# A change to a kernel

A Trainium2 kernel in Tile. Each change is traced through the code before it is run; then its result is given, and at the end why.

## The inputs

From the reference program:

~~~python
D_MODEL = 1024
BATCH = 1
SEQ = 256
DEPTH = 2
CTX_LEN = 256
GRID_W = 64
HEAD_DIM = 64
ROPE_BASE = 10000.0
Q_BLOCK = 128
EPS = 1e-6
N_MOD = 9
N_BRANCH = 4
BRANCH_W = D_MODEL // 2
A_Q_HEADS = BRANCH_W // HEAD_DIM
A_KV_HEADS = 2
A_GROUP = A_Q_HEADS // A_KV_HEADS
B_CH = BRANCH_W
CONV_W = 31
C_HEADS = BRANCH_W // (2 * HEAD_DIM)
C_V_DIM = 2 * HEAD_DIM
D_GROUPS = 4
D_GROUP_CH = BRANCH_W // D_GROUPS
D_FF = 256 * ((8 * D_MODEL // 3 + 255) // 256)
ATTN_SCALE = HEAD_DIM ** -0.5
IN_SIZES = (A_Q_HEADS * HEAD_DIM, A_KV_HEADS * HEAD_DIM, A_KV_HEADS * HEAD_DIM,
            2 * B_CH,
            C_HEADS * 2 * HEAD_DIM, C_HEADS * 2 * HEAD_DIM, C_HEADS * C_V_DIM,
            D_GROUPS * D_GROUP_CH,
            N_BRANCH * D_MODEL)
IN_COLS = sum(IN_SIZES)
kernel_name = 'hybrid_prefix_dit_block'
_drawn_inputs = setup_inputs
def setup_inputs(seed: int = 0) -> dict:
    key = jax.random.key(seed)
    ks = jax.random.split(key, 21)
    def nrm(k, shape, scale):
        return jax.random.normal(k, shape, jnp.float32) * scale
    return {
        'x': nrm(ks[0], (BATCH, SEQ, D_MODEL), 1.0),
        'c': nrm(ks[1], (BATCH, D_MODEL), 1.0),
        'ctx': nrm(ks[2], (BATCH, CTX_LEN, D_MODEL), 1.0),
        'c_ctx': nrm(ks[3], (D_MODEL,), 1.0),
        'ada_w': nrm(ks[4], (DEPTH, D_MODEL, N_MOD * D_MODEL), 0.5 * D_MODEL ** -0.5),
        'ada_b': nrm(ks[5], (DEPTH, N_MOD * D_MODEL), 0.01),
        'norm_g': 1.0 + nrm(ks[6], (DEPTH, 3, D_MODEL), 0.02),
        'ffn_w1': nrm(ks[7], (DEPTH, 2, D_MODEL, D_FF), D_MODEL ** -0.5),
        'ffn_w3': nrm(ks[8], (DEPTH, 2, D_MODEL, D_FF), D_MODEL ** -0.5),
        'ffn_w2': nrm(ks[9], (DEPTH, 2, D_FF, D_MODEL), D_FF ** -0.5),
        'w_in': nrm(ks[10], (DEPTH, D_MODEL, IN_COLS), D_MODEL ** -0.5),
        'qk_norm_a': 1.0 + nrm(ks[11], (DEPTH, 2, HEAD_DIM), 0.02),
        'conv_w': nrm(ks[12], (DEPTH, CONV_W, B_CH), CONV_W ** -0.5),
        'conv_b': nrm(ks[13], (DEPTH, B_CH), 0.01),
        'conv_ln_g': 1.0 + nrm(ks[14], (DEPTH, B_CH), 0.02),
        'conv_ln_b': nrm(ks[15], (DEPTH, B_CH), 0.01),
        'diff_lam': nrm(ks[16], (DEPTH, 4, HEAD_DIM), 0.1),
        'diff_subln_g': 1.0 + nrm(ks[17], (DEPTH, C_V_DIM), 0.02),
        'w_branch': nrm(ks[18], (DEPTH, N_BRANCH, BRANCH_W, D_MODEL), BRANCH_W ** -0.5),
        'w_out': nrm(ks[19], (DEPTH, D_MODEL, D_MODEL), D_MODEL ** -0.5),
        'final_g': 1.0 + nrm(ks[20], (D_MODEL,), 0.02),
    }
def setup_inputs(seed=0):
    import zlib
    import numpy as np
    out = dict(_drawn_inputs(seed))
    spreads = {}
    factors = {'ada_b': 3.831,
     'norm_g': 6.366,
     'qk_norm_a': 8.0,
     'conv_b': 30.493,
     'conv_ln_g': 31.728,
     'conv_ln_b': 60.013,
     'diff_lam': 3.535,
     'diff_subln_g': 27.154,
     'final_g': 8.793}
    for name, (base, spread) in spreads.items():
        noise = np.random.default_rng([zlib.crc32(name.encode()), seed]).standard_normal(out[name].shape)
        drawn = base * np.exp(spread * noise) if base else spread * noise
        out[name] = jnp.asarray(drawn.astype(out[name].dtype))
    for name, factor in factors.items():
        out[name] = (out[name] * factor).astype(out[name].dtype)
    return out
~~~

## The kernel

This version passes the check below. Parts that the changes do not touch are left out, as marked.

~~~python
import math
from contextlib import ExitStack, nullcontext
import numpy as np
import concourse.bacc as bacc
import concourse.bass as bass
import concourse.tile as tile
from concourse import mybir
from concourse.bass_utils import run_bass_kernel_spmd
F32 = mybir.dt.float32
F32R = mybir.dt.float32r
AF = mybir.ActivationFunctionType
ALU = mybir.AluOpType
AX = mybir.AxisListType
E = mybir.EngineType
PSUM = bass.MemoryType.PSUM
L, D, FF = 2, 1024, 2816
DB, FB = D // 128, FF // 128
T = 256
EPS = 1e-6
A_Q, A_K, A_V, B_A, B_G, C_Q, C_K, C_V, D_U, GATE = (
    0, 512, 640, 768, 1280, 1792, 2304, 2816, 3328, 3840)
TAPS = 31
PAD = 15
LAT, CTX, ALL = slice(0, T), slice(T, 2 * T), slice(0, 2 * T)
# ... lines 25 to 31 stand in the diff
    for _n, _w in (("ada_b", 72), ("norm_g", 24), ("conv_w", 4 * TAPS), ("conv_b", 4), ("ln_g", 4),
                   ("ln_b", 4), ("qk_g", 2), ("sub_g", 1)):
        SMALL[_n, _l] = (_at, _w)
        _at += _w
SMALL["final_g"] = (_at, 8)
SMALL["cond"] = (_at + 8, 16)
# ... lines 38 to 45 stand in the diff
EARLY = CONSTS["cos"][0]
def constants():
    out = np.zeros((128, N_CONST), np.float32)
    def put(name, a):
        o, w = CONSTS[name]
        out[:, o:o + w] = a
    put("ones", np.ones((128, 128)))
    put("ident", np.eye(128))
    t = np.arange(T)
    inv = 10000.0 ** (-np.arange(0, 32, 2) / 32)
    row, col = (t // 64)[:, None] * inv, (t % 64)[:, None] * inv
    ang = np.tile(np.concatenate([row, row, col, col], axis=1).T, (2, 1))
    sign = np.where((np.arange(128) % 32) < 16, -1.0, 1.0)[:, None]
    put("cos", np.cos(ang))
    put("sin", np.sin(ang) * sign)
# ... lines 61 to 74 stand in the diff
def spread(main, *sides):
    total, at = sum(c for c, _ in main), 0.0
    done = [0] * len(sides)
    for c, step in main:
        step()
        at += c
        for i, side in enumerate(sides):
            upto = min(len(side), int(len(side) * at / total + 1e-6))
            for f in side[done[i]:upto]:
                f()
            done[i] = upto
def stepped(steps, costs):
    return [(c, lambda: next(steps)) for c in costs]
def both(t):
    return t[:, 0], t[:, 1]
class Chunk:
    def __init__(self, hi, lo):
        self.hi, self.lo = hi, lo
    def __getitem__(self, k):
        return self.hi[:, k], self.lo[:, k]
    def wide(self, k):
        return tuple(t[:, k:k + 4].rearrange("p a b -> p (a b)") for t in (self.hi, self.lo))
class Build:
# ... lines 98 to 100 left out
        self.after = self.region = None
# ... lines 102 to 105 left out
        self.wp = pool("wp", bufs=3)
        self.tmp = pool("tmp", bufs=2)
        self.ps = pool("ps", bufs=1, space=PSUM)
# ... lines 109 to 126 left out
    def cst(self, name):
        o, w = CONSTS[name]
        return self.const[:, o:o + w] if o < EARLY else self.late[:, o - EARLY:o - EARLY + w]
    def temp(self, name, n=512):
        return self.tmp.tile([128, n], F32, tag="t", name=name, bufs=4)
    def held(self, name, n=512):
        return self.tmp.tile([128, n], F32, tag="held", name=name, bufs=2)
    def acc(self, name):
        return self.ps.tile([128, 512], F32, tag="acc", name=name, bufs=2)
    def pair(self, name):
        return self.ps.tile([128, 512], F32, tag="pair", name=name, bufs=2)
    def aux(self, name):
        return self.ps.tile([128, 512], F32, tag="aux", name=name, bufs=4)
    def raw(self, desc, pool=None, tag="raw", bufs=3, soon=True):
# ... lines 141 to 146 left out
    def cut(self, r, low="vector", pool=None, bufs=3, into=None):
        i = len(self.order)
        with self.tc.high_priority():
            if into is None:
                hi, lo = ((pool or self.wp).tile([128, 8, 128], F32R, tag=n, name=f"{n}{i}", bufs=bufs) for n in ("hi", "lo"))
            else:
                hi, lo = (t.rearrange("p (a b) -> p a b", a=8) for t in into)
            hv, lv = (t.rearrange("p a b -> p (a b)") for t in (hi, lo))
            self.nc.scalar.activation(out=hv, in_=r, func=AF.Copy)
            getattr(self.nc, low).tensor_tensor(out=lv, in0=r, in1=hv.bitcast(F32), op=ALU.subtract)
        return Chunk(hi, lo)
    def chunk(self, desc):
        return self.cut(self.raw(desc))
    def columns(self, name, idx, cols):
        return [(name, idx, np.arange(128 * k, 128 * k + 128), cols) for k in range(8)]
    def column(self, name, idx, cols):
        return self.chunk(self.columns(name, idx, cols))
    def mm3(self, out, w, x, start, stop):
        mm = self.nc.tensor.matmul
        mm(out, w[0], x[0], start=start, stop=False)
        mm(out, w[0], x[1], start=False, stop=False)
        mm(out, w[1], x[0], start=False, stop=stop)
    def mm_pair(self, out, w, k, start, stop):
        mm = self.nc.tensor.matmul
        mm(out, w[0], self.nh[:, k], start=start, stop=False)
        mm(out[:, CTX], w[1], self.nh[:, k, LAT], start=False, stop=stop)
    def mm_ahead(self, out, w, k):
        mm = self.nc.tensor.matmul
        x = self.ahead_h[:, k, 0:T + 2]
        mm(out[:, 0:T + 2], w[0], x, start=k == 0, stop=False)
        mm(out[:, LAT], w[0], self.nl[:, k, CTX], start=False, stop=False)
        mm(out[:, 0:T + 2], w[1], x, start=False, stop=k == DB - 1)
    def split(self, hi, lo, src, scale=1.0):
        nc = self.nc
        nc.scalar.activation(out=hi, in_=src, func=AF.Copy, scale=scale)
        if scale == 1.0:
            nc.vector.tensor_tensor(out=lo, in0=src, in1=hi.bitcast(F32), op=ALU.subtract)
        else:
            nc.vector.scalar_tensor_tensor(out=lo, in0=src, scalar=scale, in1=hi.bitcast(F32), op0=ALU.mult,
                                           op1=ALU.subtract)
    def n(self, k, cols):
        return self.nh[:, k, cols], self.nl[:, k, cols]
    def start(self, pool):
        nc, d = self.nc, self.d
        first = [(f"p{n}_{i}", f"ffn_w{n}", i) for i in (0, 1) for n in (1, 3)]
        raw, columns, ready, banks = [], [], [], {}
        def load_group(gi):
            i = len(self.order)
            rows = [(np.arange(128 * k, 128 * k + 128),
# ... lines 196 to 202 left out
        def load_column():
            _, name, i = first[len(columns)]
# ... lines 205 to 234 left out
                nc.tensor.matmul(spin[:, 0:128], self.cst("ones") if w is None else w,
                                 self.cst("ident") if x is None else x, start=True, stop=True)
# ... lines 237 to 256 left out
            ready.append(Chunk(*(pool.tile([128, 8, 128], F32R, tag=n, name=f"{n}f{i}", bufs=4) for n in ("hi", "lo"))))
# ... lines 258 to 315 left out
    def ada(self, l, m, pool):
        nc = self.nc
        raw, st, ahead = [], {}, 4
# ... lines 319 to 322 left out
        def step(k):
            if k == 0:
                st["ps"] = self.aux(f"ada{l}{m}")
            for g in range(4):
                nc.tensor.matmul(st["ps"][32 * g:32 * g + 32, 0:256], self.st[:, k, :], raw[k][:, 256 * g:256 * g + 256],
                                 start=k == 0, stop=k == DB - 1)
            if k + ahead < DB:
                load(k + ahead)
# ... lines 331 to 337 left out
    def ada_rows(self, l, ms, cond, products):
        nc = self.nc
        nc.sync.dma_start(out=cond, in_=self.cond)
        def step(m, b):
            r = self.raw([("ada_w.T", (l,), m * D + 128 * b + np.arange(128), np.arange(D))])
            for s in range(2):
                nc.vector.scalar_tensor_tensor(out=products[:, s], in0=r, scalar=1.0, in1=cond[:, s], op0=ALU.mult,
                                               op1=ALU.mult, accum_out=self.mod[l][:, m * DB + b, s:s + 1])
            if b == DB - 1:
                self.modulated(l, m, self.mod[l][:, m * DB:(m + 1) * DB, :])
        return [lambda m=m, b=b: step(m, b) for m in ms for b in range(DB)]
    def modulated(self, l, m, x, blocks=slice(0, DB)):
# ... lines 350 to 352 left out
        wide = lambda a: a[:, blocks].unsqueeze(2).broadcast_to([128, n, 2])
# ... lines 354 to 373 left out
        ps = self.aux(f"{name}_ps")
# ... lines 375 to 377 left out
            nc.tensor.transpose(ps[:, 128 * i:128 * i + 128], x[:, 128 * i:128 * i + 128], self.cst("ident"))
# ... lines 379 to 385 left out
        def turn(ps=ps):
            for i in range(nt):
                nc.tensor.transpose(ps[:, 128 * i:128 * i + 128], w[:, 128 * i:128 * i + 128], self.cst("ident"))
            return ps[:, 0:n]
        return turn
    def norm_parts(self, l, which, s, r, pooled=()):
# ... lines 392 to 398 left out
        def start(b):
            t[b] = self.temp(f"nt{b}", T)
            scale, shift = mods(b)
# ... lines 402 to 420 left out
    def norm(self, l, which, s, r):
        pooled = (3, 6)
        start, high, low = self.norm_parts(l, which, s, r, pooled)
        def step(i):
            if i - 2 in pooled:
                low(i - 2)
            if i < DB:
                start(i)
            if 0 <= i - 1 < DB:
                high(i - 1)
            if i >= 2 and i - 2 not in pooled:
                low(i - 2)
# ... lines 433 to 457 left out
    def close(self, l, m, last, block, n, x, w, h0s, closing, ready=(), early=0):
# ... lines 459 to 475 left out
        split = lambda low="vector": self.first.append(self.cut(raws.pop(0), low))
# ... lines 477 to 488 left out
        steps = self.norm(l2, which, 0, r)
# ... lines 490 to 501 left out
        self.after, self.level = self.context(l2, which, split, len(raws)), not early
    def close_alone(self, l, m, last, block, n, x, h0s, closing, ready):
# ... lines 504 to 511 left out
        split = lambda: self.first.append(self.cut(raws.pop(0)))
        split()
        for b in last:
# ... lines 515 to 517 left out
            add = self.epilogue(l, m, b, p, LAT, h0s.get(b))
# ... lines 519 to 556 left out
    def ahead(self, l, which, b, between=lambda: None):
        i = 3 * which * DB + b
        scale, h, hi = self.mod[l][:, i + DB, 0:1], self.h[:, b, LAT], self.ahead_h[:, b, 0:T]
# ... lines 560 to 566 left out
        hi, lo = (self.ahead_h[:, :, T + c] for c in (0, 1))
        self.nc.scalar.activation(out=hi, in_=v, func=AF.Copy)
        self.nc.vector.tensor_tensor(out=lo, in0=v, in1=hi.bitcast(F32), op=ALU.subtract)
    def context(self, l, which, split, more):
# ... lines 571 to 575 left out
        def norm():
# ... lines 577 to 654 left out
    def ffn_last(self, l, j):
        nc = self.nc
        with self.tc.tile_pool(name=f"ffn{l}{j}", bufs=1) as pool:
# ... lines 658 to 705 left out
                    nc.tensor.transpose(p[:, 128 * b:128 * b + 128], block(b), self.cst("ident"))
# ... lines 707 to 723 left out
            acc = {(t, f): self.aux(f"y{t}{f}") for t in range(2) for f in range(2)}
            chunks = {}
            def chunk(k):
                raw = self.raw([("ffn_w2", (l, j), np.arange(128 * k, 128 * k + 128), np.arange(128 * b, 128 * b + 128))
                                for b in range(DB)])
                kept = both(pool.tile([128, 2, D], F32R, name=f"w2_{k}")) if FB - late <= k < FB - 3 else None
                chunks[k] = self.cut(raw, into=kept)
            def down(k, t, f):
                wh, wl = chunks[k].wide(4 * f)
                xh, xl = (g[:, k, 128 * t:128 * t + 128] for g in (gh, gl))
                p = acc[t, f]
# ... lines 735 to 739 left out
            def residual(t, c, i):
                f = c.start // 512
                y, p = ht[t][:, c], acc[t, f][:, c.start - 512 * f:c.stop - 512 * f]
                v = self.temp(f"v{t}{i}", c.stop - c.start)
                nc.vector.tensor_tensor(out=v, in0=p, in1=gate[:, c], op=ALU.mult)
                nc.vector.tensor_tensor(out=y, in0=v, in1=y, op=ALU.add)
                nc.scalar.activation(out=v, in_=y, func=AF.Square, accum_out=sums[:, 4 * t + i:4 * t + i + 1])
            def factor(t, n):
                r = root[:, t:t + 1]
                nc.vector.tensor_reduce(out=r, in_=sums[:, 4 * t:4 * t + n], axis=AX.X, op=ALU.add)
                nc.scalar.activation(out=r, in_=r, func=AF.Sqrt, scale=1.0 / D, bias=self.eps)
# ... lines 751 to 754 left out
            cut = lambda f, n=512: slice(512 * f, 512 * f + n)
            for k in range(FB - late):
                chunk(k)
# ... lines 758 to 760 left out
            for k in range(FB - late, FB):
                chunk(k)
# ... lines 763 to 778 left out
            quarters = (slice(512, 768), slice(768, 1024))
            for i, c in enumerate(quarters):
                residual(1, c, 1 + i)
            r = factor(1, 3)
            nc.scalar.activation(out=early_gain, in_=early_gain, func=AF.Copy, scale=r)
# ... lines 784 to 787 left out
    def lambdas(self):
        nc = self.nc
        raw, prod = self.temp("lamraw", 512), self.temp("lamprod", 256)
# ... lines 791 to 794 left out
        for l, lam in enumerate(self.lam):
            init = lambda_init(l)
            nc.vector.tensor_reduce(out=lam[:, 0:2], in_=pv[:, 2 * l:2 * l + 2], axis=AX.X, op=ALU.add)
            nc.scalar.activation(out=lam[:, 0:2], in_=lam[:, 0:2], func=AF.Exp)
            nc.vector.tensor_tensor(out=lam[:, 2:3], in0=lam[:, 1:2], in1=lam[:, 0:1], op=ALU.subtract)
            nc.vector.tensor_scalar(out=lam[:, 2:3], in0=lam[:, 2:3], scalar1=-init, scalar2=None, op0=ALU.add)
            nc.vector.tensor_scalar(out=lam[:, 3:4], in0=self.sm("sub_g", l), scalar1=1.0 - init, scalar2=None,
                                    op0=ALU.mult)
    def mixing_first(self, l):
        return [self.columns("w_in", (l,), np.arange(c, c + 128)) for c in (A_K, A_V, B_G)]
    def mixing(self, l, closing):
        nc = self.nc
        S = 2 if l == 0 else 1
        streams = (0, 1)[:S]
        w = T * S
        cols = slice(0, w)
        with self.tc.tile_pool(name=f"mix{l}", bufs=2) as mp:
            tl = lambda tag, name, bufs, shape=(128, 512), dt=F32: mp.tile(list(shape), dt, tag=tag, name=name,
                                                                            bufs=bufs)
            bank = [self.acc]
            early = {"ak": self.pair("ak"), "av": self.pair("av"), "bg0": self.acc("bg0")}
            self.late = mp.tile([128, N_CONST - EARLY], F32, name="late", bufs=1)
            self.halves(list(early.values()), (512, 512, w))
            nc.sync.dma_start(out=self.late, in_=self.d["late"])
            z = [self.h[:, m, cols] for m in range(DB)] if S == 2 else [[self.h[:, 2 * t + f] for f in (0, 1)] for t in (0, 1)]
            self.park(cols)
            y = {}
            def y_tiles(br, i):
                if (br, i) not in y:
                    y[br, i] = (tl("yh", f"yh{br}{i}", 8, (128, w), F32R), tl("yl", f"yl{br}{i}", 8, (128, w), F32R))
                return y[br, i]
            def win(base, n, name, columns=None):
                if name in early:
                    return early[name]
                wk = self.column("w_in", (l,), np.arange(base, base + 128) if columns is None else columns)
                p = bank[0](name)
# ... lines 831 to 836 stand in the diff
            conv_out = [tl(f"cv{i}", f"cv{i}", 1, (128, S, T)) for i in range(4)]
            pads, half = {}, {}
            def b_gate(i):
                p = win(B_G + 128 * i, w, f"bg{i}")
                half[i] = self.temp(f"bth{i}")
                nc.scalar.activation(out=half[i][:, 0:w], in_=p[:, 0:w], func=AF.Tanh, scale=0.5)
            def b_value(i):
                p = win(B_A + 128 * i, w, f"ba{i}")
                yp = tl("yp", f"yp{i}", 2, (128, S, T + 2 * PAD))
                nc.gpsimd.memset(yp[:, :, 0:PAD], 0.0)
                nc.gpsimd.memset(yp[:, :, PAD + T:], 0.0)
                nc.vector.scalar_tensor_tensor(out=yp[:, :, PAD:PAD + T],
                                               in0=half[i][:, 0:w].rearrange("p (s t) -> p s t", t=T), scalar=1.0,
                                               in1=p[:, 0:w].rearrange("p (s t) -> p s t", t=T),
                                               op0=ALU.add, op1=ALU.mult)
                pads[i] = yp
            def taps(i, k0, k1):
                o, yp = conv_out[i], pads[i]
                for k in range(k0, k1):
                    x, wk = yp[:, :, k:k + T], cw[:, i, k:k + 1]
                    if k == 0:
                        nc.vector.tensor_scalar(out=o, in0=x, scalar1=wk, scalar2=self.sm("conv_b", l)[:, i:i + 1],
                                                op0=ALU.mult, op1=ALU.add)
                    else:
                        nc.vector.scalar_tensor_tensor(out=o, in0=x, scalar=wk, in1=o, op0=ALU.mult, op1=ALU.add)
            cn = {}
            def conv_sum():
                s = cn["sum"] = tl("yp", "cs", 2, (128, S, T + 2 * PAD))[:, :, 0:T]
                nc.vector.tensor_tensor(out=s, in0=conv_out[0], in1=conv_out[1], op=ALU.add)
                for i in (2, 3):
                    nc.vector.tensor_tensor(out=s, in0=s, in1=conv_out[i], op=ALU.add)
            def conv_mean():
                o = [t.rearrange("p s t -> p (s t)") for t in conv_out]
                ps = self.aux("cmean")
                nc.tensor.matmul(ps[:, 0:w].rearrange("p (s t) -> p s t", t=T), self.cst("ones"), cn["sum"], start=True,
                                 stop=True)
                s2 = self.held("cs2")
                for i in range(4):
                    nc.vector.scalar_tensor_tensor(out=o[i], in0=ps[:, 0:w], scalar=-1.0 / 512, in1=o[i],
                                                   op0=ALU.mult, op1=ALU.add)
                    if i == 0:
                        nc.scalar.activation(out=s2[:, 0:w], in_=o[i], func=AF.Square)
                    else:
                        q = self.temp(f"csq{i}")
                        nc.scalar.activation(out=q[:, 0:w], in_=o[i], func=AF.Square)
                        nc.vector.tensor_tensor(out=s2[:, 0:w], in0=s2[:, 0:w], in1=q[:, 0:w], op=ALU.add)
                cn["s2"] = s2
            def conv_rstd():
                cn["r"] = self.rstd(cn["s2"][:, 0:w], w, 512, f"cln{l}")
            def conv_turn():
                cn["r"] = cn["r"]()
            def conv_norm(i):
                o = conv_out[i].rearrange("p s t -> p (s t)")
                nc.vector.tensor_tensor(out=o, in0=o, in1=cn["r"], op=ALU.mult)
                nc.gpsimd.tensor_scalar(out=o, in0=o, scalar1=self.sm("ln_g", l)[:, i:i + 1],
                                        scalar2=self.sm("ln_b", l)[:, i:i + 1], op0=ALU.mult, op1=ALU.add)
                t = self.temp(f"cth{i}")
                nc.scalar.activation(out=t[:, 0:w], in_=o, func=AF.Tanh, scale=0.5)
# ... lines 895 to 935 stand in the diff
                nc.vector.tensor_tensor(out=t[:, LAT], in0=t[:, LAT], in1=self.cst("cos"), op=ALU.mult)
                nc.vector.tensor_tensor(out=rot, in0=rot, in1=self.cst("sin"), op=ALU.mult)
                nc.vector.tensor_tensor(out=t[:, LAT], in0=t[:, LAT], in1=rot, op=ALU.add)
            HALF = ((slice(0, 64), slice(64, 128)), (slice(64, 128), slice(0, 64)))
            def stack_q(t, n, name):
                out = []
                for a, (own, other) in enumerate(HALF):
                    sq = tl("sq", f"{name}{a}", 4, (128, w), F32R)
                    nc.scalar.activation(out=sq[own, 0:n], in_=t[own, 0:n], func=AF.Copy)
                    nc.vector.tensor_tensor(out=sq[other, 0:n], in0=t[own, 0:n], in1=sq[own, 0:n].bitcast(F32),
                                            op=ALU.subtract)
                    out.append(sq)
                return out
            def stack_k(t, name):
                out = []
                for a, (own, other) in enumerate(HALF):
                    kh, kl = both(tl("kk", f"{name}{a}", 3, (128, 2, 512), F32R))
                    for dst in (own, other):
                        nc.scalar.activation(out=kh[dst], in_=t[own], func=AF.Copy)
                    nc.vector.tensor_tensor(out=kl[own], in0=t[own], in1=kh[own].bitcast(F32), op=ALU.subtract)
                    if S == 2:
                        nc.vector.tensor_copy(out=kl[other], in_=kl[own].bitcast(F32))
                    else:
                        nc.scalar.activation(out=kl[other], in_=kl[own].bitcast(F32), func=AF.Copy)
                    out.append((kh, kl))
                return out
            def qk_normed(p, n, g, name):
                t, s = self.held(f"{name}t"), self.temp(f"{name}s")
                nc.scalar.activation(out=t[:, 0:n], in_=p[:, 0:n], func=AF.Copy)
# ... lines 965 to 972 left out
            def scores(sq, kt, qt, name):
                keys = ALL if qt < 2 else CTX
                nk = keys.stop - keys.start
                qs = slice(128 * qt, 128 * qt + 128)
                p = self.aux(f"s{name}")
                nc.tensor.matmul(p[:, 0:nk], sq[:, qs], kt[0][:, keys], start=True, stop=False)
                nc.tensor.matmul(p[:, 0:nk], sq[:, qs], kt[1][:, keys], start=False, stop=True)
                st = tl("stat", f"st{name}", 4, (128, 16))[:, 0:2]
                nc.vector.tensor_reduce(out=st[:, 0:1], in_=p[:, 0:nk], axis=AX.X, op=ALU.max, negate=True)
                e = tl("e", f"e{name}", 4)
# ... lines 983 to 986 left out
            def scaled(e, nk, by):
                nc.scalar.activation(out=e[:, 0:nk], in_=e[:, 0:nk], func=AF.Copy, scale=by)
            def turned(e, nk, name):
                p = self.aux(f"tp{name}")
                for k in range(nk // 128):
                    nc.tensor.transpose(p[:, 128 * k:128 * k + 128], e[:, 128 * k:128 * k + 128], self.cst("ident"))
                t = tl("pt", f"pt{name}", 4)
                nc.scalar.activation(out=t[:, 0:nk], in_=p[:, 0:nk], func=AF.Copy)
                return t
            va = tl("va", "va", 1, (128, 4, 128))
            qg = tl("qg", "qg", 1, (128, 64))[:, 0:1]
            nc.vector.tensor_scalar(out=qg, in0=self.sm("qk_g", l)[:, 0:1], scalar1=0.125, scalar2=None, op0=ALU.mult)
            ak, aq, ae, at = [], {}, {}, {}
            def a_k():
                turn = qk_normed(win(A_K, 512, "ak"), 512, self.sm("qk_g", l)[:, 1:2], f"ak{l}")
                return lambda: ak.extend(stack_k(turn(), "ak"))
            def a_v():
                p = win(A_V, 512, "av")
                t = self.temp("avt")
                nc.scalar.activation(out=t, in_=p, func=AF.Copy)
                tp = self.aux("avp")
                for k in range(4):
                    nc.tensor.transpose(tp[:, 128 * k:128 * k + 128], t[:, 128 * k:128 * k + 128], self.cst("ident"))
                nc.scalar.activation(out=va.rearrange("p a b -> p (a b)"), in_=tp, func=AF.Copy)
            def a_q(j):
                aq[j] = qk_normed(win(None, w, f"aq{j}", a_cols(j)), w, qg, f"aq{l}{j}")
            def a_q_turn(j):
# ... lines 1014 to 1021 left out
            def a_values(j, qt):
                yh, yl = y_tiles(0, j)
                o = self.aux(f"ao{j}{qt}")
# ... lines 1025 to 1029 left out
                qs = slice(128 * qt, 128 * qt + 128)
                self.split(yh[:, qs], yl[:, qs], o[:, 0:128])
            vc = tl("vc", "vc", 1, (128, 4, 512))
            lam = self.lam[l]
            cvp, cq, ck, ce, ct, co, cr = [], {}, {}, {}, {}, {}, {}
            def c_v(k2):
                if k2 == 0:
                    cvp.extend([self.acc("cv0"), self.acc("cv1"), self.pair("cv2"), self.pair("cv3")])
                ch = self.chunk([("w_in", (l,), np.arange(128 * k, 128 * k + 128),
                                  np.arange(C_V + 128 * m, C_V + 128 * m + 128)) for k in (k2, k2 + 1) for m in range(4)])
                for k in (k2, k2 + 1):
                    wh, wl = ch.wide(4 * (k - k2))
                    for t in range(4):
                        nh, nl = self.n(k, slice(128 * t, 128 * t + 128))
# ... lines 1044 to 1046 left out
                if k2 == DB - 2:
                    for t in range(4):
                        nc.scalar.activation(out=vc[:, t], in_=cvp[t], func=AF.Copy)
            def c_q(h):
                p = win(C_Q + 128 * h, w, f"cq{h}")
                t = self.held(f"cqt{h}")
                nc.scalar.activation(out=t[:, 0:w], in_=p[:, 0:w], func=AF.Copy, scale=0.125)
                rope(t)
                cq[h] = stack_q(t, w, f"cq{h}")
            def c_k(h):
                p = win(C_K + 128 * h, 512, f"ck{h}")
                t = self.held(f"ckt{h}")
                nc.scalar.activation(out=t, in_=p, func=AF.Copy)
                rope(t)
                ck[h] = stack_k(t, f"ck{h}")
            def c_scores(h, qt):
# ... lines 1063 to 1066 left out
                nc.vector.scalar_tensor_tensor(out=e0[:, 0:nk], in0=e0[:, 0:nk], scalar=s0[:, 1:2], in1=e1[:, 0:nk],
                                               op0=ALU.mult, op1=ALU.add)
                ce[h, qt] = e0, nk
            def c_turn(h, qt):
                ct[h, qt] = turned(*ce[h, qt], f"c{h}{qt}")
            def c_values(h, qt):
                s = qt // 2
                if qt == 0:
                    co[h] = self.held(f"oc{h}")
                oc = co[h]
                n, k0 = (4, 0) if s == 0 else (2, 2)
                o = self.aux(f"co{h}{qt}")
# ... lines 1079 to 1081 left out
                nc.scalar.activation(out=oc[:, 128 * qt:128 * qt + 128], in_=o[:, 0:128], func=AF.Copy)
            def c_norm(h, qt):
                if qt == 2 * S - 1:
                    oc, q = co[h], self.temp(f"oq{h}")
                    nc.scalar.activation(out=q[:, 0:w], in_=oc[:, 0:w], func=AF.Square)
                    cr[h] = self.rstd(q[:, 0:w], w, 128, f"cs{l}{h}")
            def c_out(h, qt):
                if qt == 2 * S - 1:
                    oc = co[h][:, 0:w]
                    nc.vector.scalar_tensor_tensor(out=oc, in0=oc, scalar=lam[:, 3:4], in1=cr[h](), op0=ALU.mult,
                                                   op1=ALU.mult)
                    self.split(*y_tiles(2, h), oc)
            gates = {}
            def gate(br, m):
                p = win(GATE + br * D + 128 * m, w, f"g{br}{m}")
# ... lines 1097 to 1103 stand in the diff
                    p = self.pair(f"b{br}{m}")
                    for k in range(4):
                        self.mm3(p[:, 0:w], ch[(m - m2) * 4 + k], y[br, k], k == 0, k == 3)
                    t = z[m] if first else self.temp(f"bt{br}{m}", w)
                    nc.vector.scalar_tensor_tensor(out=t, in0=gates[br, m], scalar=1.0, in1=p[:, 0:w], op0=ALU.add,
                                                   op1=ALU.mult)
                    if not first:
                        (nc.vector if br == 1 and m == DB - 1 else nc.gpsimd).tensor_tensor(out=z[m], in0=t, in1=z[m],
                                                                                           op=ALU.add)
            def finish(ms):
                for m in ms:
                    self.split(self.nh[:, m, cols], self.nl[:, m, cols], z[m], 0.5)
            def merge(br, first=False, last=False):
                out = [(8, lambda m=m: gate(br, m)) for m in range(3)]
                for m2 in range(0, DB, 2):
                    out.append((8, lambda m2=m2: branch(br, m2, first)))
                    out += [(8, lambda m=m: gate(br, m)) for m in (m2 + 3, m2 + 4) if m < DB]
# ... lines 1121 to 1132 stand in the diff
                c = GATE + br * D + 512 * f
                ch = self.chunk([("w_in", (l,), np.arange(128 * k, 128 * k + 128), np.arange(c + 128 * m, c + 128 * m + 128))
                                 for k in (k2, k2 + 1) for m in range(4)])
                for t, p in enumerate(gates[br, f]):
                    for k in (k2, k2 + 1):
                        mm3_rows(p, self.n(k, rows_of(t)), ch.wide(4 * (k - k2)), k == 0, k == DB - 1)
                if k2 == DB - 2:
                    for t, p in enumerate(gates[br, f]):
# ... lines 1141 to 1147 stand in the diff
                for t in (0, 1):
                    p = self.pair(f"b{br}{f}{t}")
                    for k in range(4):
                        mm3_rows(p, [v[:, rows_of(t)] for v in y[br, k]], ch[k // 2].wide(4 * (k % 2)), k == 0, k == 3)
                    o = z[t][f] if first else self.temp(f"bt{br}{f}{t}")
                    nc.vector.scalar_tensor_tensor(out=o, in0=gates[br, f][t], scalar=1.0, in1=p, op0=ALU.add, op1=ALU.mult)
                    if not first:
                        (nc.vector if br == 1 and f == 1 else nc.gpsimd).tensor_tensor(out=z[t][f], in0=o, in1=z[t][f],
                                                                                        op=ALU.add)
            def merge_rows(br, first=False):
                out = []
                for f in (0, 1):
                    out += [(8, lambda f=f, k2=k2: gate_rows(br, f, k2)) for k2 in range(0, DB, 2)]
                    out.append((16, lambda f=f: branch_rows(br, f, first)))
                return out
            def turn_rows(m2):
                p = self.aux(f"zt{m2}")
                v = p.rearrange("p (m t) -> p m t", m=2)
                for m in (m2, m2 + 1):
                    for t in (0, 1):
                        nc.tensor.transpose(v[:, m - m2, rows_of(t)], z[t][m // 4][:, 128 * (m % 4):128 * (m % 4) + 128],
                                            self.cst("ident"))
                self.split(self.nh[:, m2:m2 + 2, LAT], self.nl[:, m2:m2 + 2, LAT], v, 0.5)
            h0, columns = {}, {}
            last = tuple(range(DB - 1 - S, DB))
            def block(b, k):
                if b not in columns:
                    columns[b] = self.column("w_out", (l,), np.arange(128 * b, 128 * b + 128))
                return columns[b][k]
            def fetch(b):
                h0[b] = tl("pt", f"h0{b}", 4)
# ... lines 1179 to 1183 left out
            def two_out():
                for b in (0, 1):
                    fetch(b)
                half = [self.project(l, 5, b, block, DB, mixed, w, h0[b], per=6) for b in (0, 1)]
                for _ in (0, 1):
                    for steps in half:
                        next(steps)
            pairs = [(j, qt) for j in range(4) for qt in range(2 * S)]
            n = len(pairs)
            def lagged(stages, extra):
                side = []
                lag = max(d for d, _ in stages)
                for i in range(n + lag):
                    side += extra.get(i, [])
                    for d, f in stages:
                        if 0 <= i - d < n:
                            side.append(lambda f=f, a=pairs[i - d]: f(*a))
# ... lines 1201 to 1207 stand in the diff
            nconv = len(conv) // 4
            conv_tail = [conv_sum, conv_mean, conv_rstd, conv_turn] + [lambda i=i: conv_norm(i) for i in range(4)]
            turn = a_k()
            a_v()
            b_gate(0)
            b_value(0)
            turn()
            for k in range(0, DB, 2):
                c_v(k)
            a_q(0)
# ... lines 1218 to 1245 stand in the diff
            def cut_first(i):
                if i == 0:
                    into = both(tl("vc", "first0", 1, (128, 2, D), F32R))
                else:
                    into = [tl("kk", f"first{i}{c}", 3, (128, 2, 512), F32R).rearrange("p a b -> p (a b)") for c in (0, 1)]
                ready.append(self.cut(self.raw(closing[2][i]), into=into))
            if S == 2:
                main = merge(1, last=True)
                main.append((16, two_out))
                main += [(8, lambda b=b: out_proj(b)) for b in range(2, last[0])]
                main[-2:-2] = [(0, lambda: cut_first(0))]
                main.append((0, lambda: cut_first(1)))
                spread(main)
# ... lines 1259 to 1261 left out
            else:
                self.ahead_h = tl("ahead", "ahead", 1, (128, DB, T + 64), F32R)
                self.ahead_shift(1, 2)
                ada = self.ada(1, 8, mp)
                main = [f for _, f in merge(1)]
                between = {2: ada[0:2], 4: [lambda: cut_first(0)], 6: ada[2:4], 8: [lambda: turn_rows(0), lambda: turn_rows(2)],
                           9: [lambda: cut_first(1)]}
                for i, f in enumerate(main):
                    for g in between.get(i, ()):
# ... lines 1271 to 1276 left out
                half = [self.project(l, 5, b, block, DB, mixed, w, h0[b], per=4) for b in (0, 1)]
# ... lines 1278 to 1303 left out
def small_params(a):
    out = np.zeros((128, N_SMALL), np.float32)
    def put(key, v):
        o, w = SMALL[key]
        out[:, o:o + w] = v
    fm = lambda v: v.reshape(-1, 128).T
    for l in range(L):
        put(("ada_b", l), fm(a["ada_b"][l]))
        put(("norm_g", l), fm(a["norm_g"][l].reshape(-1)))
        put(("conv_w", l), a["conv_w"][l].reshape(TAPS, 4, 128).transpose(2, 1, 0).reshape(128, -1))
        put(("conv_b", l), fm(a["conv_b"][l]))
        put(("ln_g", l), fm(a["conv_ln_g"][l]))
        put(("ln_b", l), fm(a["conv_ln_b"][l]))
        put(("qk_g", l), np.concatenate([a["qk_norm_a"][l], a["qk_norm_a"][l]], axis=1).T)
        put(("sub_g", l), a["diff_subln_g"][l][:, None])
    put("final_g", fm(a["final_g"]))
    put("cond", np.stack([a["c"][0].reshape(8, 128).T, a["c_ctx"].reshape(8, 128).T], axis=2).reshape(128, 16))
    return out
def kernel(**inputs):
# ... lines 1323 to 1325 left out
    arrays = {
        "h0": np.ascontiguousarray(np.concatenate([fm(a["x"][0]), fm(a["ctx"][0])], axis=2)),
# ... lines 1328 to 1342 left out
    for i, desc in enumerate(b.order):
        at = 0
        for name, idx, rows, cols in desc:
            m = a[name[:-2]][idx].T if name.endswith(".T") else a[name][idx]
            if rows[-1] - rows[0] == len(rows) - 1:
                part = m[rows[0]:rows[-1] + 1][:, cols]
# ... lines 1349 to 1356 left out
~~~

## The check

Each version is built for the chip and then run in the instruction-level simulator with its race detector on. The run must end, and the outputs must be finite and agree with the reference within bounds. A version can fail by a data race, a semaphore race, a deadlock, NaN or inf, wrong values, a read of memory that it has not written, or a refusal by the build. The simulator fills memory that was never written with NaN and refuses most reads of bytes that still belong to an earlier tile. Tile gives a tile its slot at its first write; tiles of one tag take their slots in the order in which the code first writes them, while other ready work may be reordered; a deadlock over slots is found when the kernel is built.

## Change 1, to the kernel above

~~~diff
--- before.py
+++ after.py
@@ -25,7 +25,6 @@
 N_CHUNKS = L * ((2 * 3 * DB * FB + DB * 62 + 16 * DB + 64) // 8 + 72)
 def a_cols(j):
     return np.concatenate([np.arange(64 * j, 64 * j + 64), np.arange(256 + 64 * j, 256 + 64 * j + 64)])
-MIRRORED = np.concatenate([np.arange(64), [64], 128 - np.arange(1, 64)])
 SMALL = {}
 _at = 0
 for _l in range(L):
@@ -38,8 +37,8 @@
 N_SMALL = _at + 24
 CONSTS = {}
 _at = 0
-for _n, _w in (("ones", 128), ("ident", 128), ("cos", T), ("sin", T), ("chan", 192),
-               ("ce", 128), ("se", 128), ("co", 128), ("so", 128)):
+for _n, _w in (("ones", 128), ("ident", 128), ("cos", T), ("sin", T), ("cc", 128), ("cs", 128),
+               ("te", 128), ("to", 128)):
     CONSTS[_n] = (_at, _w)
     _at += _w
 N_CONST = _at
@@ -61,14 +60,11 @@
     k = np.arange(128)
     th = 2 * np.pi * np.outer(k, k) / 128
     norm = 1.0 / math.sqrt(T * 128)
-    put("chan", np.concatenate([np.cos(th)[:, 0:64], np.sin(th)[:, 0:64], np.cos(th)[:, 64:65], np.zeros((128, 63))],
-                               axis=1) * norm)
-    te = 2 * np.pi * np.outer(k, 2 * k) / T
-    to = 2 * np.pi * np.outer(k, 2 * k + 1) / T
-    put("ce", np.cos(te))
-    put("se", -np.sin(te))
-    put("co", np.cos(to))
-    put("so", -np.sin(to))
+    put("cc", np.cos(th) * norm)
+    put("cs", np.sin(th) * norm)
+    even, odd = (2 * np.pi * np.outer(k, 2 * np.arange(64) + e) / T for e in (0, 1))
+    put("te", np.concatenate([np.cos(even), np.cos(np.pi * k)[:, None], np.sin(even)[:, 1:]], axis=1))
+    put("to", np.concatenate([np.cos(odd), np.sin(odd)], axis=1))
     return out
 def lambda_init(l):
     return 0.8 - 0.6 * math.exp(-0.3 * l)
@@ -831,6 +827,12 @@
                 for k in range(DB):
                     self.mm3(p[:, 0:n], wk[k], self.n(k, slice(0, n)), k == 0, k == DB - 1)
                 return p
+            def mm3_rows(out, x, w, start, stop):
+                mm = nc.tensor.matmul
+                mm(out, x[0], w[0], start=start, stop=False)
+                mm(out, x[0], w[1], start=False, stop=False)
+                mm(out, x[1], w[0], start=False, stop=stop)
+            rows_of = lambda t: slice(128 * t, 128 * t + 128)
             cw = tl("cw", "cw", 1, (128, 4 * TAPS + 4))[:, 0:4 * TAPS].rearrange("p (i k) -> p i k", k=TAPS)
             nc.vector.tensor_scalar(out=cw, in0=self.sm("conv_w", l).rearrange("p (i k) -> p i k", k=TAPS),
                                     scalar1=0.5, scalar2=None, op0=ALU.mult)
@@ -895,41 +897,41 @@
                 nc.vector.scalar_tensor_tensor(out=o, in0=t[:, 0:w], scalar=1.0, in1=o, op0=ALU.add, op1=ALU.mult)
                 yh, yl = y_tiles(1, i)
                 self.split(yh, yl, o, 0.5)
-            fsd, fab = {}, {}
-            def f_columns(g):
-                p = win(D_U + 128 * g, w, f"du{g}")
-                u = self.temp(f"u{g}")
-                nc.scalar.activation(out=u[:, 0:w], in_=p[:, 0:w], func=AF.Copy)
-                uv = u[:, 0:w].rearrange("p (s e t) -> p s e t", e=2, t=128)
-                sd = tl("e", f"sd{g}", 4, (128, S, 2, 128))
-                nc.vector.tensor_tensor(out=sd[:, :, 0], in0=uv[:, :, 0], in1=uv[:, :, 1], op=ALU.add)
-                nc.vector.tensor_tensor(out=sd[:, :, 1], in0=uv[:, :, 0], in1=uv[:, :, 1], op=ALU.subtract)
-                fsd[g] = sd
+            u, fpq = [], {}
+            def f_columns(k2):
+                if k2 == 0:
+                    u.extend(p(f"du{i}") for i, p in enumerate([self.acc, self.acc, self.pair, self.pair][-2 * S:]))
+                ch = self.chunk([("w_in", (l,), np.arange(128 * k, 128 * k + 128), np.arange(c, c + 128))
+                                 for k in (k2, k2 + 1) for c in range(D_U, D_U + 512, 128)])
+                for i, p in enumerate(u):
+                    for k in (k2, k2 + 1):
+                        mm3_rows(p, self.n(k, rows_of(i)), ch.wide(4 * (k - k2)), k == 0, k == DB - 1)
+                    if k2 == DB - 2 and i % 2:
+                        v = self.temp(f"u{i}")
+                        nc.scalar.activation(out=v, in_=u[i - 1], func=AF.Copy)
+                        for e, op in enumerate((ALU.add, ALU.subtract)):
+                            nc.vector.tensor_tensor(out=self.h[:, 3 + i + e], in0=v, in1=p, op=op)
+            def f_tokens(g):
+                q = self.aux(f"fa{g}")
+                for s in range(S):
+                    for e, name in enumerate(("te", "to")):
+                        nc.tensor.matmul(q[:, 256 * s + e:256 * s + 256:2], self.h[:, 4 + 2 * s + e, 128 * g:128 * g + 128],
+                                         self.cst(name), start=True, stop=True)
+                fpq[g] = tl("pt", f"pq{g}", 4)
+                nc.scalar.activation(out=fpq[g][:, 0:w], in_=q[:, 0:w], func=AF.Copy)
             def f_channels(g):
-                for s in range(S):
-                    q = self.aux(f"fa{g}{s}")
-                    for e in range(2):
-                        nc.tensor.matmul(q[:, 256 * e:256 * e + 129], fsd[g][:, s, e], self.cst("chan")[:, 0:129],
-                                         start=True, stop=True)
-                    a = tl("pt", f"ab{g}{s}", 4, (128, 2, 2, 128))
-                    v = q.rearrange("p (e f) -> p e f", e=2)
-                    copy = lambda out, x, by: nc.scalar.activation(out=out, in_=x, func=AF.Copy, scale=by)
-                    copy(a[:, :, :, 0:64], v[:, :, 0:128].rearrange("p e (c f) -> p e c f", c=2), 1.0)
-                    copy(a[:, :, 0, 65:128], v[:, :, 1:64], 1.0)
-                    copy(a[:, :, 0, 64:65], v[:, :, 128:129], 1.0)
-                    copy(a[:, :, 1, 64:128], v[:, :, 64:128], -1.0)
-                    fab[g, s] = a
-            def f_tokens(g):
-                o = self.aux(f"fo{g}")
-                for s in range(S):
-                    for e, (cn_, sn_) in enumerate((("ce", "se"), ("co", "so"))):
-                        v = o[:, 256 * s + 128 * e:256 * s + 128 * e + 128]
-                        nc.tensor.matmul(v, fab[g, s][:, e, 0], self.cst(cn_), start=True, stop=False)
-                        nc.tensor.matmul(v, fab[g, s][:, e, 1], self.cst(sn_), start=False, stop=True)
+                by = lambda a: a.rearrange("p (s r) -> p s r", r=T)
+                o, pq = self.aux(f"fo{g}"), by(fpq[g][:, 0:w])
+                ov = by(o[:, 0:w])
+                nc.tensor.matmul(ov[:, :, 0:129], self.cst("cc"), pq[:, :, 0:129], start=True, stop=True)
+                nc.tensor.matmul(ov[:, :, 129:T], self.cst("cs"), pq[:, :, 129:T], start=True, stop=True)
+                sine, f = (by(self.temp(f"f{n}{g}")[:, 0:w]) for n in ("s", "t"))
+                nc.scalar.activation(out=sine[:, :, 1:128], in_=ov[:, :, 129:T], func=AF.Copy)
+                nc.scalar.activation(out=f[:, :, 0:129:128], in_=ov[:, :, 0:129:128], func=AF.Copy)
+                nc.vector.tensor_tensor(out=f[:, :, 1:128], in0=ov[:, :, 1:128], in1=sine[:, :, 1:128], op=ALU.subtract)
+                nc.vector.tensor_tensor(out=f[:, :, 255:128:-1], in0=ov[:, :, 1:128], in1=sine[:, :, 1:128], op=ALU.add)
                 yh, yl = y_tiles(3, g)
-                src = o[:, 0:w].rearrange("p (s e r) -> p s r e", s=S, e=2)
-                form = lambda a: a.rearrange("p (s r e) -> p s r e", s=S, e=2)
-                self.split(form(yh), form(yl), src)
+                self.split(by(yh), by(yl), f)
             def rope(t):
                 rot = self.temp("rot", T)
                 nc.vector.stream_shuffle(out=rot, in_=t[:, LAT], mask=[(i + 16) % 32 for i in range(32)])
@@ -1097,7 +1099,7 @@
                 gates[br, m] = tl("gate", f"gt{br}{m}", 3, (128, w))
                 nc.scalar.activation(out=gates[br, m], in_=p[:, 0:w], func=AF.Tanh, scale=0.5)
             def branch(br, m2, first):
-                rows = lambda k: a_cols(k) if br == 0 else 128 * k + (MIRRORED if br == 3 else np.arange(128))
+                rows = lambda k: a_cols(k) if br == 0 else 128 * k + np.arange(128)
                 ch = self.chunk([("w_branch", (l, br), rows(k), np.arange(128 * m, 128 * m + 128))
                                  for m in (m2, m2 + 1) for k in range(4)])
                 for m in (m2, m2 + 1):
@@ -1121,12 +1123,6 @@
                     if last and m2 >= 4:
                         out.append((0, lambda m2=m2: finish(range(6) if m2 == 4 else (m2, m2 + 1))))
                 return out
-            def mm3_rows(out, x, w, start, stop):
-                mm = nc.tensor.matmul
-                mm(out, x[0], w[0], start=start, stop=False)
-                mm(out, x[0], w[1], start=False, stop=False)
-                mm(out, x[1], w[0], start=False, stop=stop)
-            rows_of = lambda t: slice(128 * t, 128 * t + 128)
             def gate_rows(br, f, k2):
                 if k2 == 0:
                     gates[br, f] = [self.acc(f"g{br}{f}{t}") for t in (0, 1)]
@@ -1141,7 +1137,7 @@
                         g = gates[br, f][t] = tl("gate", f"gt{br}{f}{t}", 4)
                         nc.scalar.activation(out=g, in_=p, func=AF.Tanh, scale=0.5)
             def branch_rows(br, f, first):
-                rows = lambda k: a_cols(k) if br == 0 else 128 * k + (MIRRORED if br == 3 else np.arange(128))
+                rows = lambda k: a_cols(k) if br == 0 else 128 * k + np.arange(128)
                 c = 512 * f
                 ch = [self.chunk([("w_branch", (l, br), rows(k), np.arange(c + 128 * m, c + 128 * m + 128))
                                   for k in (k2, k2 + 1) for m in range(4)]) for k2 in (0, 2)]
@@ -1201,7 +1197,8 @@
                 return side
             per = 2 * S
             side_a = lagged([(2, a_values), (1, a_turn), (0, a_scores)],
-                            {per * j - d: [lambda f=f, j=j: f(j)] for j in range(1, 4) for d, f in ((2, a_q), (1, a_q_turn))})
+                            {per * j - d: [lambda f=f, j=j: f(j)] for j in range(1, 4) for d, f in ((2, a_q), (1, a_q_turn))
+                             if (j, d) != (1, 2)})
             side_c = lagged([(3, c_out), (2, c_values), (2, c_norm), (1, c_turn), (0, c_scores)],
                             {per * h - 1: [lambda h=h: c_q(h), lambda h=h: c_k(h)] for h in range(1, 4)})
             conv = [lambda i=i, k=k: taps(i, k, min(k + 3, TAPS)) for i in range(4) for k in range(0, TAPS, 3)]
@@ -1218,28 +1215,31 @@
             b_gate(1)
             a_q_turn(0)
             b_value(1)
-            def four(g, between):
-                def step():
-                    f_channels(g)
-                    between()
-                    f_tokens(g)
-                return (8 + 4 * S if S == 2 else 20, step)
+            a_q(1)
             def b_block(i):
                 return [(8, lambda: b_gate(i)), (8, lambda: b_value(i))]
             if S == 1:
                 merge = merge_rows
             gates_first = merge(3, first=True)
-            if S == 2:
-                cover = [lambda g=g: f_columns(g + 1) for g in range(3)] + [gates_first.pop(0)[1]]
-            else:
+            if S == 1:
                 bank[0] = self.pair
-                steps = [gates_first.pop(0)[1] for _ in range(4)]
-                cover = [lambda g=g: (f_columns(g + 1), steps[g]()) for g in range(3)] + [steps[3]]
+            into = [(8, lambda k2=k2: f_columns(k2)) for k2 in range(0, DB, 2)]
+            fourier = [gates_first.pop(0) for _ in range(3 - S)]
+            def two_groups(g, cover):
+                def step():
+                    for f in (lambda: f_tokens(g), lambda: f_tokens(g + 1), cover, lambda: f_channels(g),
+                              lambda: f_channels(g + 1)):
+                        f()
+                return (8 + 4 * S, step)
+            fourier += [two_groups(g, gates_first.pop(0)[1]) for g in (0, 2)]
+            gates_first[0:0] = b_block(2) if S == 2 else []
+            if S == 1:
                 gates_first.insert(2, gates_first.pop(0))
-            fourier = [(8, lambda: f_columns(0))] + [four(g, cover[g]) for g in range(4)]
             at1, at2 = 2 * nconv + 2, 3 * nconv
-            spread(fourier + gates_first[:6] + b_block(2) + gates_first[6:] + [(8, lambda: c_q(0)), (8, lambda: c_k(0))],
-                   side_a, conv[:at1])
+            gates_first += [] if S == 2 else b_block(2)
+            beside = 10 if S == 2 else 6
+            spread(into, side_a[:beside], conv[:4])
+            spread(fourier + gates_first + [(8, lambda: c_q(0)), (8, lambda: c_k(0))], side_a[beside:], conv[4:at1])
             spread(b_block(3) + merge(0), side_c, conv[at1:at2])
             spread(merge(2), conv[at2:] + conv_tail)
             ready = []
~~~

### Trace

1. Hunks in order.
 - `MIRRORED` is removed, so the index no longer reorders the branch-3 rows.
 - `CONSTS` drops `chan, ce, se, co, so` and gains `cc, cs, te, to`, 128 columns each. The late part is 512+512 = 1024 columns, formerly 1216.
 - `constants()` fills the new tables.
 - `mm3_rows` and `rows_of` move earlier.
 - `f_columns` now makes token rows in PSUM (tags acc and pair) and writes sums to `self.h[:, 4..7]`.
 - `f_tokens` runs first (aux, tag `pt`), then `f_channels` (aux, two `t` temps).
 - `branch` and `branch_rows` use natural rows for br 3.
 - `side_a` loses `a_q(1)`, which is now called directly.
 - The schedule is split in two `spread` calls, and `b_block(2)` moves.

2. Tables. `te` is cos for r = 0,2..126 (64), `cos(pi k)` for r = 128 (1), and sin for r = 2..126 (63), total 128. `to` is 64 cos and 64 sin for r = 1..127. Both widths match `put`. Any leftover use of a removed name? `chan`, `MIRRORED`, `fsd` and `fab` appear only in removed lines among those printed, and so does `ce` as a constant's name. `cst` reads `self.late`, loaded by `dma_start(out=self.late, in_=self.d["late"])`. The declaration of `d["late"]` is in left-out lines.

3. `f_columns`, S=2. At k2=0, `[-4:]` gives du0, du1 in acc and du2, du3 in pair. Each `chunk` has 2×4 blocks, and `wide(4*(k-k2))` yields [128,512] for row k. The stationary is `self.n(k, rows_of(i))`, 128 tokens, F32R against F32R. Start is at k=0, stop at k=7. At k2=6: i=1 copies u[0] and writes h[4] = sum, h[5] = difference; i=3 writes h[6], h[7]. S=1: `[-2:]` gives two pair banks and h[4], h[5]. Each tensor_tensor has one PSUM input (p) and one SBUF input (v), within the one-PSUM-input limit in the Trainium skill's PSUM page. Four chunks per layer replace four `win` columns, so the `N_CHUNKS` count is unchanged.

4. Does the use of `self.h` destroy live data? `self.park(cols)` comes before, in code order, and its name and the later `fetch` suggest a save; the bodies are left out. In S=2, h[4..7] are also z[4..7], written by `branch(3, m2>=4, first)`. Those branches need `y[3, k]` for every k, so they follow `f_channels` in the program and by data. In S=1, z uses h[0..3] only, and h[4], h[5] carry the sums. Context columns of h[4], h[5] are overwritten in layer 1, as z already overwrites those of h[0..3]. Tile tracks these accesses.

5. `f_tokens`. The output `q[:, 256*s+e:256*s+256:2]` has 128 columns for e = 0 and for e = 1, and the moving table has 128. Position 2j+e: j=0 gives r = 0, 1 cos; j=63 gives 126, 127; j=64 gives cos 128 at 128 and sin 1 at 129; j=127 gives sin 126 at 254 and sin 127 at 255. So 0..128 hold P and 128+r holds Q. Even r use the sum and odd r the difference of the token halves, which is right. Does the second `start=True` damage the first result? The skill's PSUM page says it clears bits, not data, and nothing accumulates later. All of `q[:, 0:w]` is written before the copy.

6. `f_channels`. ov[0:129] = cc·P; ov[129:256] = cs·Q for r = 1..127. `sine[1:128]` takes 127 values. f[0] and f[128] come from `0:129:128`; f[1:128] = P−Q; `255:128:-1` covers 255..129, 127 elements, matching r = 1..127 mirrored, with P+Q. That is the real part of the 2-D transform, with no column of f left unwritten. sine column 0 is never read. Channels are in natural order, so `128*k + np.arange(128)` agrees. Operands are F32 on both matmul sides. Whether the slice accepts a negative step in the builder is not shown; the VectorE page names step −1 as a hardware pattern.

7. Do side steps need acc or pair while `u` holds them? S=2: side_a is i=0: scores (1 item); i=1: turn, scores (3); i=2: values, turn, scores (6); i=3: a_q_turn(1), values, turn, scores (10). `beside = 10` stops before `a_q(2)` at i=6. None of the ten takes acc or pair as printed; `a_q_turn`'s body is partly hidden. S=1: i=0: scores; i=1: a_q_turn(1), turn, scores; i=2 begins with a_q(2), index 4, inside `side_a[:6]`. That a_q uses `bank[0] = self.pair`, and both pair slots belong to `u`. Spread over costs 8,8,8,8: upto is int(1.5)=1, 3, int(4.5)=4, 6. Index 4 runs only after the fourth step, when k2=6 has finished both reads. It closes.

8. `a_q(1)` before the split: its rstd appears to keep an aux tile until `a_q_turn(1)`. In S=2 six aux tiles are made between (three scores, two turns, one values). One held slot leaves three; Tile takes a slot from the free pool, so the others rotate. sq: aq0 holds two and aq1 two, of four. held: one of two.

9. Tag `yp`, bufs 2. `b_block(2)` in S=2 now directly follows `fourier`. Main total: 40 + 16 + 72 + 16 = 144; conv[4:24] has 20 items. Before `b_value(2)`, at = 48, int(6.67) = 6, so conv 4..9 are traced. Conv 10 (`taps(0,30,31)`) is still to come and reads yp0, while yp2's first write needs a slot. Is it a cycle? Conv 10 runs after the next step (at = 56, upto 7). It needs yp0, cw and conv_out[0], and no new slot and nothing from `b_value(2)`. The waiting memset and its consumer are simply not ready, so the tap can go ahead of them. The ba2 acc bank stays held meanwhile, which the tap does not need. A delay, not a deadlock. S=1: total 136, at = 112 gives 16, so channel 0 is finished.

10. `pads[2]` is read from conv 22, item 18 of the second spread. S=2: written by at = 56, when only 7 items are done. S=1: after b_value at 120/136, 17 items are done. Both precede the read.

11. Tag `pt`, bufs 4: two pq tiles live inside one `two_groups`, plus at most two attention tiles; every reader follows without needing a newer tile. Gate order: S=2 uses gates 0, 1, 2 in `fourier` and then branch 0, with three `gate` slots. S=1 uses all four gate_rows of f=0 there, and the `insert(2, ...)` places branch 0 after two gates of f=1 as before.

12. Weighing: algebra, widths, slots and order close. The riskiest new access is the pair bank taken by `a_q(2)` in layer 1, closed by `int(len(side) * at / total + 1e-6)` giving 4 after the third step. Remaining doubt: the negative-step slice at build, and the yp wait of step 9. The forecast is a pass.

Verdict before the run: it passes the check (chance of passing: 83 in 100).

### Result

The version passed the check. It also gave the right result on a Trainium2 chip.

## Why change 1 passed

A near version deadlocked:

~~~text
DeadlockException: Deadlock detected!
Tile aq1_3722 (needed by I-3723, InstMatmult from kernel.py::162) is waiting for a slot of tag 'acc' of pool 'ps' (bufs=2); all of that tag's slots are held by du0_3599, du1_3600.
Tile hi157_4144 (needed by I-4146, InstActivation from kernel.py::151) is waiting for a slot of tag 'hi' of pool 'wp' (bufs=3); all of that tag's slots are held by hi152_3718, hi155_3913, hi156_3998.
Tile raw159_4371 (needed by I-4372, InstDMACopy from kernel.py::141) is waiting for a slot of tag 'raw' of pool 'wp' (bufs=3); all of that tag's slots are held by raw156_4142, raw157_4201, raw158_4314.
[cut]
~~~

From that version to this one:

~~~diff
--- before.py
+++ after.py
@@ -1198,5 +1198,6 @@
             per = 2 * S
             side_a = lagged([(2, a_values), (1, a_turn), (0, a_scores)],
-                            {per * j - d: [lambda f=f, j=j: f(j)] for j in range(1, 4) for d, f in ((2, a_q), (1, a_q_turn))})
+                            {per * j - d: [lambda f=f, j=j: f(j)] for j in range(1, 4) for d, f in ((2, a_q), (1, a_q_turn))
+                             if (j, d) != (1, 2)})
             side_c = lagged([(3, c_out), (2, c_values), (2, c_norm), (1, c_turn), (0, c_scores)],
                             {per * h - 1: [lambda h=h: c_q(h), lambda h=h: c_k(h)] for h in range(1, 4)})
@@ -1215,4 +1216,5 @@
             a_q_turn(0)
             b_value(1)
+            a_q(1)
             def b_block(i):
                 return [(8, lambda: b_gate(i)), (8, lambda: b_value(i))]
@@ -1222,6 +1224,6 @@
             if S == 1:
                 bank[0] = self.pair
-            fourier = [(8, lambda k2=k2: f_columns(k2)) for k2 in range(0, DB, 2)]
-            fourier += [gates_first.pop(0) for _ in range(3 - S)]
+            into = [(8, lambda k2=k2: f_columns(k2)) for k2 in range(0, DB, 2)]
+            fourier = [gates_first.pop(0) for _ in range(3 - S)]
             def two_groups(g, cover):
                 def step():
@@ -1236,5 +1238,7 @@
             at1, at2 = 2 * nconv + 2, 3 * nconv
             gates_first += [] if S == 2 else b_block(2)
-            spread(fourier + gates_first + [(8, lambda: c_q(0)), (8, lambda: c_k(0))], side_a, conv[:at1])
+            beside = 10 if S == 2 else 6
+            spread(into, side_a[:beside], conv[:4])
+            spread(fourier + gates_first + [(8, lambda: c_q(0)), (8, lambda: c_k(0))], side_a[beside:], conv[4:at1])
             spread(b_block(3) + merge(0), side_c, conv[at1:at2])
             spread(merge(2), conv[at2:] + conv_tail)
~~~

The weakest place is layer 0 (S == 2), where `u.extend(...)` in `f_columns` takes both `acc` and both `pair` slots until the k2 = 6 step empties them. Any other user of those tags traced in between needs a bank that `u` cannot yet give up.

The near version did this. `a_q(1)` stood at index 3 of `side_a`; with 54 side items over a main total of 176, it was traced after the second `f_columns` step. Its `win` then asks for `acc`, matching "aq1_3722 ... held by du0_3599, du1_3600".

The message is cut, so the closing edge is only likely. hi153 and hi154 are not among the holders, so the k2 = 4 and 6 products had probably run and only the emptying was stuck. Its `v = self.temp(f"u{i}")` shares tag `t` with the temp of `qk_normed` for aq1, traced earlier. Tiles of one tag are first written in code order, so v waits for aq1, aq1 for `acc`, `acc` for v. The waits for `hi` and `raw` look like followers.

Here `if (j, d) != (1, 2)` drops that entry and `a_q(1)` is called before `bank[0] = self.pair` and before `f_columns`. In layer 0 `side_a[:beside]` holds no `a_q`, so `a_q(2)` and `a_q(3)` come in the next `spread`; in layer 1 it holds `a_q(2)`, traced after the step that empties `u`. The deciding rule is the given slot rule, with the message and code.

The trace in hindsight. Step 7 decided it: it asked whether side steps take `acc` or `pair` while `u` holds them, and counted ten items with no `a_q` (S == 2) and `a_q(2)` at index 4 only after the fourth step (S == 1). It did not name the `t` ordering, and step 12 ranks the layer 1 `a_q(2)` first although moving `a_q(1)` was the repair that the near run tests. Step 8's "three scores, two turns" counts one aux tile per `a_scores` and per `a_turn`, whose bodies are left out: a guess, and likely too low, since `stack_q` makes two tiles for each j and `scores` takes one of them. Steps 2, 4 and 7 also lean on unseen lines, and say so or say "suggest". The pass settles the negative-step slice and the `yp` wait; the separate chip run also gave right values.

To carry over. When a change makes one step sequence hold every slot of a PSUM tag across several traced steps, list each side step interleaved among them and check that none takes that tag, or waits on it for a first write in another tag that the emptying needs later.
